# A change to a kernel

A Trainium2 kernel in Tile for eight cores. Each change is traced through the code before it is run; then its result is given, and at the end why.

## The inputs

From the reference program:

~~~python
D_MODEL = 1024
BATCH = 1
SEQ = 2048
DEPTH = 1
GRID_W = 64
Q_BLOCK = 128
ROPE_THETA = 10000.0
EPS = 1e-6
D_MIX = D_MODEL
A_HEAD_DIM = 64
A_WIDTH = D_MIX // 2
A_HEADS = A_WIDTH // A_HEAD_DIM
A_KV_HEADS = 2
B_WIDTH = D_MIX - A_WIDTH
B_V_HEAD_DIM = 128
B_HEADS = B_WIDTH // B_V_HEAD_DIM
B_NOPE_DIM = 64
B_ROPE_DIM = 32
B_QK_DIM = B_NOPE_DIM + B_ROPE_DIM
B_Q_RANK = 384
B_KV_RANK = 256
_SIZES = (
    A_WIDTH,
    A_KV_HEADS * A_HEAD_DIM,
    A_KV_HEADS * A_HEAD_DIM,
    A_WIDTH,
    B_Q_RANK,
    B_KV_RANK,
    B_ROPE_DIM,
    B_WIDTH,
)
N_IN = int(sum(_SIZES))
_SPLITS = tuple(int(v) for v in np.cumsum(_SIZES)[:-1])
kernel_name = "hybrid_gqa_mla_parallel_groups"
_drawn_inputs = setup_float32
def setup_float32(seed: int = 0) -> dict:
    key = jax.random.key(0)
    ks = jax.random.split(key, 16)
    f32 = jnp.float32
    def w(k, shape, fan_in):
        return jax.random.normal(k, shape, f32) * (fan_in ** -0.5)
    def gain(k, shape):
        return 1.0 + 0.02 * jax.random.normal(k, shape, f32)
    return {
        "x": jax.random.normal(ks[0], (BATCH, SEQ, D_MODEL), f32),
        "norm_in": gain(ks[1], (DEPTH, D_MODEL)),
        "w_in": w(ks[2], (DEPTH, D_MODEL, N_IN), D_MODEL),
        "a_q_norm": gain(ks[3], (DEPTH, A_HEAD_DIM)),
        "a_k_norm": gain(ks[4], (DEPTH, A_HEAD_DIM)),
        "b_cq_norm": gain(ks[5], (DEPTH, B_Q_RANK)),
        "b_ckv_norm": gain(ks[6], (DEPTH, B_KV_RANK)),
        "w_uq": w(ks[7], (DEPTH, B_Q_RANK, B_HEADS * B_QK_DIM), B_Q_RANK),
        "w_ukv": w(ks[8], (DEPTH, B_KV_RANK, B_HEADS * (B_NOPE_DIM + B_V_HEAD_DIM)), B_KV_RANK),
        "b_q_norm": gain(ks[9], (DEPTH, B_QK_DIM)),
        "b_k_norm": gain(ks[10], (DEPTH, B_QK_DIM)),
        "w_out": w(ks[11], (DEPTH, D_MIX, D_MODEL), D_MIX),
    }
def setup_float32(seed=0):
    import zlib
    import numpy as np
    out = dict(_drawn_inputs(seed))
    spreads = {}
    factors = {'norm_in': 8.0,
     'a_q_norm': 8.0,
     'a_k_norm': 8.0,
     'b_cq_norm': 8.0,
     'b_ckv_norm': 8.0,
     'b_q_norm': 8.0,
     'b_k_norm': 8.0}
    for name, (base, spread) in spreads.items():
        noise = np.random.default_rng([zlib.crc32(name.encode()), seed]).standard_normal(out[name].shape)
        drawn = base * np.exp(spread * noise) if base else spread * noise
        out[name] = __import__('jax').numpy.asarray(drawn.astype(out[name].dtype))
    for name, factor in factors.items():
        out[name] = (out[name] * factor).astype(out[name].dtype)
    return out
def setup_inputs():
    return {k: jnp.asarray(v).astype(jnp.bfloat16) for k, v in setup_float32(0).items()}
~~~

## The kernel

This version passes the check below.

~~~python
import numpy as np
import concourse.bass as bass
import concourse.tile as tile
from concourse import mybir
from concourse.libnrt import PhysicalAddress, get_dma_mask_from_physical, logical_to_physical_core_id
F32 = mybir.dt.float32
F16 = mybir.dt.float16
BF16 = mybir.dt.bfloat16
AF = mybir.ActivationFunctionType
ALU = mybir.AluOpType
AX = mybir.AxisListType
S = 2048
D = 1024
EPS = 1e-6
NH = 8
NB = 4
GRID_W = 64
VW = 2 * 65 + 4 * 129
def input_shard_spec():
    return {"x": (None, ("core_a", "core_b", "hbm"), None)}
def _rope_tables():
    def tab(dim):
        half = dim // 2
        inv = 1.0 / (10000.0 ** (np.arange(0, half, 2, dtype=np.float64) / half))
        tok = np.arange(S)
        row = (tok // GRID_W)[:, None] * inv[None, :]
        col = (tok % GRID_W)[:, None] * inv[None, :]
        c = np.concatenate([np.cos(row), np.cos(row), np.cos(col), np.cos(col)], 1)
        s = np.concatenate([-np.sin(row), np.sin(row), -np.sin(col), np.sin(col)], 1)
        return c, s
    ca, sa = tab(64)
    cb, sb = tab(32)
    t = np.concatenate([ca, sa, cb, sb], 1).astype(np.float32)
    return t.reshape(8, 2, 128, 192).transpose(0, 2, 1, 3).copy()
def kernel(tc, ins, outs):
    from contextlib import ExitStack
    with ExitStack() as es:
        _kernel(tc, ins, outs, es)
def _kernel(tc, ins, outs, es):
    nc = tc.nc
    groups = [list(range(8))]
    rope_d = nc.inline_tensor(_rope_tables().reshape(8 * 128, 384), name="rope_tab")
    id_d = nc.inline_tensor(np.eye(128, dtype=np.float16), name="ident16")
    import ml_dtypes
    idb_d = nc.inline_tensor(np.eye(128).astype(ml_dtypes.bfloat16), name="identb16")
    x, w_in, w_uq, w_ukv, w_out, out = ins["x"], ins["w_in"], ins["w_uq"], ins["w_ukv"], ins["w_out"], outs[0]
    cst = es.enter_context(tc.tile_pool(name="cst", bufs=1))
    wk = es.enter_context(tc.tile_pool(name="wk", bufs=2))
    ps = es.enter_context(tc.tile_pool(name="ps", bufs=1, space=bass.MemoryType.PSUM))
    PSB = {"s": 3, "p1": 2, "am": 3}
    def drop(tl):
        held_am.discard(slot_of[tl[:].name][1])
    held_am = set()
    def bank(tag, shape=(128, 512), dt=F32, hold=False):
        if tag == "am":
            i = min((k for k in range(3) if k not in held_am), key=lambda k: slots[tag][k])
            tl = ps.tile(list(shape), dt, name="bk_am", tag=f"am{i}", bufs=1)
            if hold:
                held_am.add(i)
        else:
            tl = ps.tile(list(shape), dt, name="bk_" + tag, tag=tag, bufs=PSB[tag])
            i = min(range(PSB[tag]), key=lambda k: slots[tag][k])
        nm = tl[:].name
        slots[tag][i] += 0.01
        last_use[nm] = slots[tag][i] + 0.06
        slot_of[nm] = (tag, i)
        return tl
    nc.scalar.preload_act_table_set("natural_log_exp_and_others")
    es.enter_context(tc.manual_schedule())
    free = {"pe": 0.6, "act": 0.2, "dve": 0.2, "pool": 0.5, "dma": 1.2}
    writes = {}
    last_use = {}
    stage_end = [0.0]
    def region(ap):
        pitch, n = ap.ap[0]
        off = ap.offset if isinstance(ap.offset, int) else 0
        ext = sum((c - 1) * abs(st) for st, c in ap.ap[1:]) + 1
        p0, f0 = off // pitch, off % pitch
        return p0, p0 + n, f0, f0 + ext
    def ready(ap):
        r, t = region(ap), 0.0
        for q, e in writes.get(ap.name, ()):
            if e > t and r[0] < q[1] and q[0] < r[1] and r[2] < q[3] and q[2] < r[3]:
                t = e
        return t
    def wrote(ap, e):
        w = writes.setdefault(ap.name, [])
        w.append((region(ap), e))
        if len(w) > 96:
            del w[0]
    def cols(ap):
        n = 1
        for d in ap.shape[1:]:
            n *= d
        return n
    class _Q:
        def __init__(self, eng, key):
            self._e, self._k = eng, key
        def __getattr__(self, nm):
            fn = getattr(self._e, nm)
            key = self._k
            def call(*args, **kw):
                aps = [v for v in list(args) + list(kw.values()) if isinstance(v, bass.AP)]
                outs_ = [aps[0]] + [kw[k] for k in ("accum_out",) if k in kw]
                ins_ = [v for v in aps if all(v is not o for o in outs_)]
                n = max(cols(v) for v in aps[:2])
                psum = any(v.name.startswith("bk_") for v in aps)
                wide = psum or any(v.dtype == F32 for v in aps)
                if key == "pe":
                    n = cols(kw["rhs"]) if "rhs" in kw else 128
                    d = 0.0
                elif key == "act":
                    d = 0.05 + n * 0.836e-3 + (0.093 if "accum_out" in kw else 0.0) + (0.135 if "bias" in kw and not isinstance(kw["bias"], float) else 0.0)
                elif key == "dve":
                    d = 0.068 + n * (1.042e-3 if wide else 0.522e-3)
                else:
                    d = 0.1 + n * (0.85e-3 if nm == "memset" else 2.1e-3)
                t = free[key]
                for v in ins_:
                    t = max(t, ready(v) + (0.07 if key == "pe" else 0.12))
                for v in outs_:
                    t = max(t, last_use.get(v.name, 0.0) if key == "pe" else 0.0)
                if key == "pe":
                    k = int((t - 0.6) / 3.41)
                    d = n * (0.513e-3 if tick.get(k - 1, 0) >= 3060 else 0.83e-3)
                    tick[k] = tick.get(k, 0) + n
                free[key] = e = t + d
                for v in outs_:
                    wrote(v, e)
                for v in aps:
                    if v.name in slot_of:
                        tag, i = slot_of[v.name]
                        slots[tag][i] = max(slots[tag][i], e)
                stage_end[0] = max(stage_end[0], e)
                return fn(*args, **kw)
            return call
    tick = {}
    slots = {k: [0.0] * v for k, v in PSB.items()}
    slot_of = {}
    V_, A_, P_, T_ = _Q(nc.vector, "dve"), _Q(nc.scalar, "act"), _Q(nc.gpsimd, "pool"), _Q(nc.tensor, "pe")
    SY_ = nc.sync
    def dma_in(dst, src, dur, after=-1.0):
        free["dma"] = max(free["dma"], after + 1.4) + dur
        wrote(dst, free["dma"] + 0.95)
        return SY_.dma_start(out=dst, in_=src)
    xb = cst.tile([128, 2, D], BF16, name="xb")
    gi = cst.tile([8, 128], BF16, name="gi")
    gm = cst.tile([5, 128], BF16, name="gm")
    ident = cst.tile([128, 128], F16, name="ident")
    identb = cst.tile([128, 128], BF16, name="identb")
    nc.scalar.dma_start(out=gi[:], in_=ins["norm_in"][0, :].rearrange("(j p) -> j p", p=128))
    nc.scalar.dma_start(out=identb[:], in_=idb_d[:, :])
    for t in range(2):
        dma_in(xb[:, t, :], x[0, t * 128:(t + 1) * 128, :], 0.8)
    W = cst.tile([128, 8, 2464], BF16, name="W")
    wv = w_in[0].rearrange("(j p) n -> p j n", p=128)
    def load_w(a, b, after=-1.0):
        for j in range(8):
            wrote(W[:, j, a:b], max(free["dma"], after + 1.4) + (b - a) * 0.0062 + 0.95)
        free["dma"] = max(free["dma"], after + 1.4) + (b - a) * 0.0062
        return nc.sync.dma_start(out=W[:, :, a:b], in_=wv[:, :, a:b])
    pid = nc.gpsimd.partition_id()
    rope = cst.tile([128, 2, 192], F32, name="rope")
    nc.gpsimd.dma_start(out=rope[:].rearrange("p t f -> p (t f)"), in_=rope_d[bass.ds(pid * 128, 128), :])
    nc.gpsimd.dma_start(out=gm[0:2, :], in_=ins["b_ckv_norm"][0, :].rearrange("(j p) -> j p", p=128))
    nc.gpsimd.dma_start(out=gm[2:5, :], in_=ins["b_cq_norm"][0, :].rearrange("(j p) -> j p", p=128))
    grow = cst.tile([1, 128], BF16, name="grow")
    growb = cst.tile([1, 192], BF16, name="growb")
    nc.scalar.dma_start(out=grow[:, 64:128], in_=ins["a_k_norm"][:, :])
    nc.scalar.dma_start(out=grow[:, 0:64], in_=ins["a_q_norm"][:, :])
    free["dma"] += 0.2
    load_w(512, 768)
    free["dma"] += 0.6
    load_w(0, 256)
    load_w(256, 512)
    nc.sync.dma_start(out=ident[:], in_=id_d[:, :])
    free["dma"] += 0.2
    nc.sync.dma_start(out=growb[:, 96:192], in_=ins["b_k_norm"][:, :])
    nc.sync.dma_start(out=growb[:, 0:96], in_=ins["b_q_norm"][:, :])
    load_w(1664, 1952)
    wukv = cst.tile([128, 2, 768], BF16, name="wukv")
    dma_in(wukv[:], w_ukv[0].rearrange("(j p) n -> p j n", p=128), 1.2)
    wuq = cst.tile([128, 3, 384], BF16, name="wuq")
    wo = cst.tile([128, 8, D], BF16, name="wo")
    KA = cst.tile([128, 8, 2, 256], F16, name="KA")
    KB = cst.tile([128, 8, 4, 256], F16, name="KB")
    VA = cst.tile([128, 8, 2, 130], BF16, name="VA")
    VB = cst.tile([128, 8, 2, 516], BF16, name="VB")
    kaS = cst.tile([64, 2, 256], F16, name="kaS")
    kbS = cst.tile([96, 4, 256], F16, name="kbS")
    vaS = cst.tile([128, 2, 130], BF16, name="vaS")
    vbS = cst.tile([128, 2, 516], BF16, name="vbS")
    QA = cst.tile([128, 8, 256], F16, name="QA")
    QB = cst.tile([128, 4, 256], F16, name="QB")
    SG = cst.tile([128, 2, D], F32, name="SG")
    ZA = [cst.tile([128, 2, 128], F16, name=f"ZA{i}") for i in range(2)]
    ZB = [cst.tile([128, 128], F16, name=f"ZB{i}") for i in range(2)]
    ones1 = cst.tile([1, 128], BF16, name="ones1")
    epsb = cst.tile([128, 1], F32, name="epsb")
    ONES = float(np.array([0x3C003C00], np.uint32).view(np.float32)[0])
    wz = cst.tile([128, 512], BF16, name="wz")
    V_.memset(wz[:].bitcast(F32), 0.0)
    V_.memset(epsb[:], EPS)
    def warm(n, c=512):
        pwz = bank("p1" if n > 4 else "am")
        for _ in range(n):
            T_.matmul(pwz[:, 0:c], lhsT=wz[:, 0:128], rhs=wz[:, 0:c], start=True, stop=True)
    warm(8)
    V_.memset(KA[64:128].rearrange("p a b c -> p (a b c)").bitcast(F32), ONES)
    V_.memset(ones1[:], 1.0)
    V_.memset(QA[64:128].rearrange("p a b -> p (a b)").bitcast(F32), 0.0)
    for t in range(2):
        V_.memset(vaS[:, t, :].rearrange("p (k c) -> p k c", c=65)[:, :, 64:65], -1.0)
        V_.memset(vbS[:, t, :].rearrange("p (k c) -> p k c", c=129)[:, :, 128:129], -1.0)
    def fill(ap, val):
        P_.memset(ap.bitcast(F32), val)
    cc_cm = tc.collective(replica_groups=groups, shared_outs=[KA[0:64], VA[:], VB[:], KB[0:96]], sems=4)
    cc = cc_cm.__enter__()
    sm = cc.sems
    def bcast(i, dst, src, pat):
        free["dma"] = max(free["dma"], ready(src) + 0.6) + (1.46, 1.48, 5.87, 4.37)[i]
        wrote(dst, free["dma"] + 0.35)
        return cc.remote_dma_broadcast_einops(dst, src, remote_sem=sm[i], repeat="R p f -> S p R f")
    xT = cst.tile([128, 2, 8, 128], F16, name="xT")
    gcol = cst.tile([128, 13], F32, name="gcol")
    gt = cst.tile([128, 320], F32, name="gt")
    pg = bank("s", (128, 8), BF16)
    ssx = cst.tile([128, 2], F32, name="ssx")
    rx = cst.tile([128, 2], F32, name="rx")
    lnx = cst.tile([128, 2], F32, name="lnx")
    rxs = {n: cst.tile([128, 2], F32, name=f"rx{n}") for n in (64, 256, 384)}
    nrx = cst.tile([128, 2], F32, name="nrx")
    pxt = [bank("am" if i < 3 else "s", (128, 4, 128), BF16) for i in range(4)]
    def sqx(t):
        junk = wk.tile([128, D], BF16, name="junk", tag="junk")
        A_.activation(junk[:], xb[:, t, :], AF.Square, accum_out=ssx[:, t:t + 1])
    sqx(0)
    sqx(1)
    T_.transpose(pg[:], gi[:], identb[0:8, 0:8])
    V_.tensor_copy(gcol[:, 0:8], pg[:])
    for i in range(4):
        t, j0 = i // 2, 4 * (i % 2)
        for j in range(4):
            T_.transpose(pxt[i][:, j, :], xb[:, t, (j0 + j) * 128:(j0 + j + 1) * 128], identb[:])
        if i != 1:
            V_.tensor_tensor(xT[:, t, j0:j0 + 4, :], pxt[i][:], gcol[:, j0:j0 + 4].unsqueeze(2).to_broadcast([128, 4, 128]), op=ALU.mult)
        else:
            for j in range(4):
                A_.activation(xT[:, 0, 4 + j, :], pxt[1][:, j, :], AF.Copy, scale=gcol[:, 4 + j:5 + j])
    T16 = cst.tile([128, 2, 4, 2, 96], F16, name="T16")
    def mk_tables(idx, goff, n, rdim, coff):
        no = n - rdim
        if no:
            P_.tensor_copy(T16[:, :, idx, 0, 0:no], gt[:, goff:goff + no].unsqueeze(1).to_broadcast([128, 2, no]))
        P_.tensor_tensor(T16[:, :, idx, 0, no:n], rope[:, :, coff:coff + rdim],
                         gt[:, goff + no:goff + n].unsqueeze(1).to_broadcast([128, 2, rdim]), op=ALU.mult)
        c = rdim // 4
        for a in range(2):
            for b in range(2):
                o = (2 * a + b) * c
                so = goff + no + (2 * a + 1 - b) * c
                P_.tensor_tensor(T16[:, :, idx, 1, no + o:no + o + c], rope[:, :, coff + rdim + o:coff + rdim + o + c],
                                 gt[:, so:so + c].unsqueeze(1).to_broadcast([128, 2, c]), op=ALU.mult)
    A_.activation(lnx[:], ssx[:], AF.Ln, bias=epsb[:], scale=1.0 / D)
    A_.activation(rx[:], lnx[:], AF.Exp, scale=-0.5)
    for n in (64, 256, 384):
        V_.tensor_scalar_mul(rxs[n][:], rx[:], float(1.0 / np.sqrt(n)))
    V_.tensor_scalar_mul(lnx[:], lnx[:], -0.5)
    V_.tensor_scalar_mul(nrx[:], rx[:], -1.0)
    def proj(ap, t, a, b):
        for j in range(8):
            T_.matmul(ap, lhsT=xT[:, t, j, :], rhs=W[:, j, a:b], start=(j == 0), stop=(j == 7), skip_group_check=True)
    def proj_g(ap, t, a, b):
        for j in range(8):
            T_.matmul(ap, lhsT=xT[:, t, j, :], rhs=W[:, j, a:b], start=(j == 0), stop=(j == 7), skip_group_check=True)
            if j % 2:
                yield "h"
    def rstd(ss, n, tag):
        r = wk.tile([128, n], F32, name="rstd", tag=tag)
        A_.activation(r[:], ss, AF.Ln, bias=epsb[:])
        A_.activation(r[:], r[:], AF.Exp, scale=-0.5)
        return r
    def norm_rope(src, H, Dh, rdim, idx, t, o, rr, fast=False, sb=False, sqt=None, done=None):
        no = Dh - rdim
        hs = None if sb else "h"
        sq = wk.tile([128, H, Dh], F32, name="sq", tag="sq")[:] if sqt is None else sqt.rearrange("p (h d) -> p h d", h=H)
        A_.activation(sq, src, AF.Square, scale=rxs[64][:, t:t + 1] if rr else float(Dh ** -0.5))
        yield hs, 1.2
        ss = wk.tile([128, H], F32, name="ss", tag="ss")
        V_.tensor_reduce(ss[:], sq, axis=AX.X, op=ALU.add)
        yield hs, 1.4
        r = wk.tile([128, H], F32, name="rq", tag="rq")
        A_.activation(r[:], ss[:], AF.Ln, bias=epsb[:])
        if rr:
            A_.activation(r[:], r[:], AF.Exp, scale=-0.5, bias=lnx[:, t:t + 1])
        else:
            A_.activation(r[:], r[:], AF.Exp, scale=-0.5)
        yield hs, 1.2
        E_ = V_ if fast else P_
        qn = wk.tile([128, H, Dh], F16, name="qn", tag="qn")
        (P_ if sb else V_).tensor_tensor(qn[:], src, r[:].unsqueeze(2).to_broadcast([128, H, Dh]), op=ALU.mult)
        if done is not None:
            done()
        yield None, (0.3 if sb else 1.0)
        E_.tensor_tensor(o, qn[:], T16[:, t, idx, 0, 0:Dh].unsqueeze(1).to_broadcast([128, H, Dh]), op=ALU.mult)
        t2 = wk.tile([128, H, rdim], F16, name="t2", tag="t2")
        t2v = t2[:].rearrange("p h (a b c) -> p h a b c", a=2, b=2)
        qv = qn[:, :, no:Dh].rearrange("p h (a b c) -> p h a b c", a=2, b=2)
        Ts = T16[:, t, idx, 1, no:Dh].rearrange("p (a b c) -> p a b c", a=2, b=2)
        for b in range(2):
            E_.tensor_tensor(t2v[:, :, :, b, :], qv[:, :, :, 1 - b, :], Ts[:, :, b, :].unsqueeze(1).to_broadcast([128, H, 2, rdim // 4]), op=ALU.mult)
        E_.tensor_tensor(o[:, :, no:Dh], o[:, :, no:Dh], t2[:], op=ALU.add)
        yield None, (1.3 if fast else 3.2)
    def run(g):
        for _ in g:
            pass
    def qa_half(t, g, src, fast=False):
        qo = wk.tile([128, 4, 64], F16, name="qo", tag="qo")
        yield from norm_rope(src.rearrange("p (h d) -> p h d", h=4), 4, 64, 64, 0, t, qo[:], True, fast, not fast)
        pt = bank("am", (64, 4, 128), F16)
        for h in range(4):
            T_.transpose(pt[:, h, :], qo[:, h, :], ident[:])
        if fast:
            V_.tensor_copy(QA[0:64, 4 * g:4 * g + 4, t * 128:(t + 1) * 128], pt[:])
        else:
            A_.copy(QA[0:64, 4 * g:4 * g + 4, t * 128:(t + 1) * 128], pt[:])
        yield None
    pA = bank("s", (128, 2, 256))
    for t in range(2):
        proj(pA[:, t, :], t, 512, 768)
    pg2 = bank("s", (128, 128))
    T_.matmul(pg2[:], lhsT=ones1[:], rhs=grow[:], start=True, stop=True)
    pqa = bank("p1", (128, 256))
    proj(pqa[:], 0, 0, 256)
    kv4 = pA[:].rearrange("p t (h d) -> p t h d", d=64)
    sqk = wk.tile([128, 2, 2, 64], F32, name="sqk", tag="sqk")
    for t in range(2):
        A_.activation(sqk[:, t], kv4[:, t, 0:2, :], AF.Square, scale=rxs[64][:, t:t + 1])
    A_.copy(gt[:, 64:128], pg2[:, 64:128])
    A_.activation(gt[:, 0:64], pg2[:, 0:64], AF.Copy, scale=0.125)
    mk_tables(1, 64, 64, 64, 0)
    mk_tables(0, 0, 64, 64, 0)
    gq0 = qa_half(0, 0, pqa[:], True)
    next(gq0)
    ssk = wk.tile([128, 2, 2], F32, name="ssk", tag="ssk")
    V_.tensor_reduce(ssk[:], sqk[:], axis=AX.X, op=ALU.add)
    next(gq0)
    rk = wk.tile([128, 4], F32, name="rk", tag="rk")
    A_.activation(rk[:], ssk[:].rearrange("p t h -> p (t h)"), AF.Ln, bias=epsb[:])
    for t in range(2):
        A_.activation(rk[:, 2 * t:2 * t + 2], rk[:, 2 * t:2 * t + 2], AF.Exp, scale=-0.5, bias=lnx[:, t:t + 1])
    next(gq0)
    pqb = bank("p1", (128, 256))
    proj(pqb[:], 0, 256, 512)
    kn = wk.tile([128, 2, 2, 64], F16, name="kn", tag="kn")
    V_.tensor_tensor(kn[:], kv4[:, :, 0:2, :], rk[:].rearrange("p (t h) -> p t h", t=2).unsqueeze(3).to_broadcast([128, 2, 2, 64]), op=ALU.mult)
    for t in range(2):
        A_.activation(vaS[:, t, :].rearrange("p (k c) -> p k c", c=65)[:, :, 0:64], kv4[:, t, 2:4, :], AF.Copy, scale=rx[:, t:t + 1])
    q0s = cst.tile([128, 256], F32, name="q0s")
    A_.copy(q0s[:], pqb[:])
    ko = wk.tile([128, 2, 2, 64], F16, name="ko", tag="ko")
    kt2 = wk.tile([128, 2, 2, 64], F16, name="kt2", tag="kt2")
    V_.tensor_tensor(ko[:], kn[:], T16[:, :, 1, 0, 0:64].unsqueeze(2).to_broadcast([128, 2, 2, 64]), op=ALU.mult)
    for a in range(2):
        for b in range(2):
            o, so = (2 * a + b) * 16, (2 * a + 1 - b) * 16
            V_.tensor_tensor(kt2[:, :, :, o:o + 16], kn[:, :, :, so:so + 16],
                             T16[:, :, 1, 1, o:o + 16].unsqueeze(2).to_broadcast([128, 2, 2, 16]), op=ALU.mult)
    V_.tensor_tensor(ko[:], ko[:], kt2[:], op=ALU.add)
    next(gq0)
    next(gq0)
    warm(2)
    ptk = bank("am", (64, 2, 256), F16)
    for t in range(2):
        for h in range(2):
            T_.transpose(ptk[:, h, t * 128:(t + 1) * 128], ko[:, t, h, :], ident[:])
    ka_last = A_.copy(kaS[:], ptk[:])
    pL = [bank("s", (128, 288)) for t in range(2)]
    proj(pL[0][:], 0, 1664, 1952)
    run(gq0)
    proj(pL[1][:], 1, 1664, 1952)
    n0 = bcast(0, KA[0:64].rearrange("p r k t -> p r (k t)"), kaS[:].rearrange("p k t -> p (k t)"), None)
    n1 = bcast(1, VA[:].rearrange("p r t f -> p r (t f)"), vaS[:].rearrange("p t f -> p (t f)"), None)
    DEP = mybir.DependencyInfo(mybir.DependencyClass.Sync, mybir.DependencyReason.DATA)
    i1 = load_w(1280, 1664)
    i2 = dma_in(wuq[:], w_uq[0].rearrange("(j p) n -> p j n", p=128), 0.9)
    i3 = load_w(768, 1280)
    for ii in (i1, i2, i3):
        tc.add_manual_dep(ii.ins, ka_last.ins.name, DEP, reason="loads behind the exchange")
    for z in ZA:
        fill(z[:].rearrange("p a b -> p (a b)"), 0.0)
    ssc = cst.tile([128, 2], F32, name="ssc")
    kr = cst.tile([128, 2, 32], F32, name="kr")
    sskr = cst.tile([128, 2], F32, name="sskr")
    rc = wk.tile([128, 2], F32, name="rc", tag="rc")
    cn = cst.tile([128, 2, 256], F16, name="cn")
    cT = cst.tile([128, 2, 2, 128], F16, name="cT")
    sq4 = cst.tile([128, 2, 4, 64], F32, name="sq4")
    knr = cst.tile([128, 2, 4, 64], F32, name="knr")
    krr = cst.tile([128, 2, 32], F32, name="krr")
    kr2 = cst.tile([128, 2, 32], F32, name="kr2")
    ss4 = cst.tile([128, 2, 4], F32, name="ss4")
    kb = cst.tile([128, 2, 4, 96], F16, name="kb")
    knn = cst.tile([128, 2, 4, 64], F16, name="knn")
    for t in range(2):
        sqc = wk.tile([128, 256], BF16, name="sqc", tag="junk")
        A_.activation(sqc[:], pL[t][:, 0:256], AF.Square, scale=rxs[256][:, t:t + 1], accum_out=ssc[:, t:t + 1])
    A_.activation(rc[:], ssc[:], AF.Ln, bias=epsb[:])
    for t in range(2):
        A_.activation(rc[:, t:t + 1], rc[:, t:t + 1], AF.Exp, scale=-0.5, bias=lnx[:, t:t + 1])
    pg2b = bank("am", (128, 192))
    pg3 = bank("s", (128, 5), BF16)
    T_.matmul(pg2b[:], lhsT=ones1[:], rhs=growb[:], start=True, stop=True)
    T_.transpose(pg3[:], gm[:], identb[0:5, 0:5])
    for t in range(2):
        A_.activation(cn[:, t, :], pL[t][:, 0:256], AF.Copy, scale=rc[:, t:t + 1])
    A_.copy(gcol[:, 8:13], pg3[:])
    A_.activation(gt[:, 128:224], pg2b[:, 0:96], AF.Copy, scale=float(1.0 / np.sqrt(96.0)))
    A_.copy(gt[:, 224:320], pg2b[:, 96:192])
    for t in range(2):
        A_.activation(kr[:, t, :], pL[t][:, 256:288], AF.Copy, scale=rx[:, t:t + 1])
    mk_tables(3, 224, 96, 32, 128)
    def lat():
        ptc = bank("am", (128, 2, 2, 128), F16)
        for t in range(2):
            for j in range(2):
                T_.transpose(ptc[:, t, j, :], cn[:, t, j * 128:(j + 1) * 128], ident[:])
        for j in range(2):
            A_.activation(cT[:, :, j, :], ptc[:, :, j, :], AF.Copy, scale=gcol[:, 8 + j:9 + j])
        yield None, 1.0
        for t in range(2):
            for i in range(2):
                pu = bank("am", (128, 384))
                for j in range(2):
                    T_.matmul(pu[:], lhsT=cT[:, t, j, :], rhs=wukv[:, j, i * 384:(i + 1) * 384], start=(j == 0), stop=(j == 1))
                puv = pu[:].rearrange("p (h d) -> p h d", h=2)
                A_.activation(sq4[:, t, 2 * i:2 * i + 2, :], puv[:, :, 0:64], AF.Square, scale=float(96.0 ** -0.5))
                vb_last = A_.copy(vbS[:, t, 258 * i:258 * (i + 1)].rearrange("p (k c) -> p k c", c=129)[:, :, 0:128], puv[:, :, 64:192])
                A_.copy(knr[:, t, 2 * i:2 * i + 2, :], puv[:, :, 0:64])
                yield None, 0
        i2 = load_w(1952, 2464)
        tc.add_manual_dep(i2.ins, vb_last.ins.name, DEP, reason="load behind the exchange")
        for t in range(2):
            sq3 = wk.tile([128, 32], F32, name="sq3", tag="sq3")
            A_.activation(sq3[:], kr[:, t, :], AF.Square, scale=float(96.0 ** -0.5), accum_out=sskr[:, t:t + 1])
        n2 = bcast(2, VB[:].rearrange("p r t f -> p r (t f)"), vbS[:].rearrange("p t f -> p (t f)"), None)
        P_.tensor_tensor(krr[:], kr[:], T16[:, :, 3, 0, 64:96], op=ALU.mult)
        for a in range(2):
            for b in range(2):
                o, so = (2 * a + b) * 8, (2 * a + 1 - b) * 8
                P_.tensor_tensor(kr2[:, :, o:o + 8], kr[:, :, so:so + 8], T16[:, :, 3, 1, 64 + o:64 + o + 8], op=ALU.mult)
        P_.tensor_tensor(krr[:], krr[:], kr2[:], op=ALU.add)
        fill(QB[96:128].rearrange("p a b -> p (a b)"), 0.0)
        mk_tables(2, 128, 96, 32, 128)
        yield "d", 0
        V_.tensor_reduce(ss4[:], sq4[:], axis=AX.X, op=ALU.add)
        V_.tensor_tensor(ss4[:], ss4[:], sskr[:].unsqueeze(2).to_broadcast([128, 2, 4]), op=ALU.add)
        yield None, 1.2
        r4 = rstd(ss4[:].rearrange("p t h -> p (t h)"), 8, "r4")
        r4v = r4[:].rearrange("p (t h) -> p t h", t=2)
        yield None, 0.9
        V_.tensor_tensor(knn[:], knr[:], r4v.unsqueeze(3).to_broadcast([128, 2, 4, 64]), op=ALU.mult)
        P_.tensor_tensor(kb[:, :, :, 64:96], krr[:].unsqueeze(2).to_broadcast([128, 2, 4, 32]), r4v.unsqueeze(3).to_broadcast([128, 2, 4, 32]), op=ALU.mult)
        V_.tensor_tensor(kb[:, :, :, 0:64], knn[:], T16[:, :, 3, 0, 0:64].unsqueeze(2).to_broadcast([128, 2, 4, 64]), op=ALU.mult)
        fill(KB[96:128].rearrange("p a b c -> p (a b c)"), ONES)
        yield None, 1.6
        for t in range(2):
            pt3 = bank("am", (96, 4, 128), F16)
            for h in range(4):
                T_.transpose(pt3[:, h, :], kb[:, t, h, :], ident[:])
            kb_last = A_.copy(kbS[:, :, t * 128:(t + 1) * 128], pt3[:])
            yield None, 0
        n3 = bcast(3, KB[0:96].rearrange("p r k t -> p r (k t)"), kbS[:].rearrange("p k t -> p (k t)"), None)
        i3 = dma_in(wo[:], w_out[0].rearrange("(j p) n -> p j n", p=128), 6.4)
        for ii in (i3,):
            tc.add_manual_dep(ii.ins, kb_last.ins.name, DEP, reason="loads behind the exchange")
        cc.wait_inc(sm[2], n2, acquire=[VB[:]])
        cc.wait_inc(sm[3], n3, acquire=[KB[0:96]])
        cc_cm.__exit__(None, None, None)
        yield None
    cc.wait_inc(sm[0], n0, acquire=[KA[0:64]])
    cc.wait_inc(sm[1], n1, acquire=[VA[:]])
    y = {}
    sscq = cst.tile([128, 2], F32, name="sscq")
    def cq_path(t, fast=False):
        pc = bank("am", (128, 384), hold=True)
        yield from proj_g(pc[:], t, 1280, 1664)
        A_.activation(wk.tile([128, 384], BF16, name="sqcq", tag="junk")[:], pc[:], AF.Square, scale=rxs[384][:, t:t + 1],
                      accum_out=sscq[:, t:t + 1])
        r = wk.tile([128, 1], F32, name="rcq", tag="rcq")
        A_.activation(r[:], sscq[:, t:t + 1], AF.Ln, bias=epsb[:])
        A_.activation(r[:], r[:], AF.Exp, scale=-0.5, bias=lnx[:, t:t + 1])
        cqn = wk.tile([128, 384], F16, name="cqn", tag="cqn")
        A_.activation(cqn[:], pc[:], AF.Copy, scale=r[:, 0:1])
        drop(pc)
        yield None, 2.2
        pt2 = bank("am", (128, 3, 128), F16)
        for j in range(3):
            T_.transpose(pt2[:, j, :], cqn[:, j * 128:(j + 1) * 128], ident[:])
        cqT = wk.tile([128, 3, 128], F16, name="cqT", tag="cqT")
        for j in range(3):
            A_.activation(cqT[:, j, :], pt2[:, j, :], AF.Copy, scale=gcol[:, 10 + j:11 + j])
        yield "a", 1.1
        pu = bank("am", (128, 384), hold=True)
        for j in range(3):
            T_.matmul(pu[:], lhsT=cqT[:, j, :], rhs=wuq[:, j, :], start=(j == 0), stop=(j == 2))
        yield "h"
        qo = wk.tile([128, 4, 96], F16, name="qbo", tag="qbo")
        yield from norm_rope(pu[:].rearrange("p (h d) -> p h d", h=4), 4, 96, 32, 2, t, qo[:], False, fast, done=lambda: drop(pu))
        pt = bank("am", (96, 4, 128), F16)
        for h in range(4):
            T_.transpose(pt[:, h, :], qo[:, h, :], ident[:])
        A_.copy(QB[0:96, :, t * 128:(t + 1) * 128], pt[:])
        yield "a"
    def gate(t, i):
        pgt = bank("am", hold=True)
        yield from proj_g(pgt[:], t, 768 if i == 0 else 1952, 1280 if i == 0 else 2464)
        gs = wk.tile([128, 512], F32, name="gs", tag="gs", bufs=3)
        yield "h", 0.3
        V_.tensor_scalar(gs[:], pgt[:], nrx[:, t:t + 1], 80.0, op0=ALU.mult, op1=ALU.min)
        drop(pgt)
        yield None, 1.8
        e = wk.tile([128, 512], F32, name="ge", tag="ge")
        A_.activation(e[:], gs[:], AF.Exp)
        yield None
        A_.activation(e[:], e[:], AF.Ln, bias=1.0)
        yield None
        A_.activation(e[:], e[:], AF.Exp, scale=-1.0)
        P_.tensor_tensor(SG[:, t, i * 512:(i + 1) * 512], gs[:], e[:], op=ALU.mult)
        yield None
    units = []
    for t in range(2):
        units += [("A", t, g) for g in range(4)] + [("B", t, h) for h in range(4)]
    mx = {}
    def p1_seq():
        for u, (kind, t, g) in enumerate(units):
            for uu, nm in ((2, "q0b"), (4, "kb"), (4, "cq0"), (8, "qa1"), (12, "cq1")):
                if u == uu:
                    need(nm)
            H = 2 if kind == "A" else 1
            mx[u] = wk.tile([128, H, 4], F32, name="mx", tag="mx" + kind)
            for h in range(H):
                for c in range(4):
                    pb = bank("p1")
                    if kind == "A":
                        T_.matmul(pb[:], lhsT=QA[:, 2 * g + h, t * 128:(t + 1) * 128], rhs=KA[:, 2 * c:2 * c + 2, g // 2, :], start=True, stop=True)
                    else:
                        T_.matmul(pb[:], lhsT=QB[:, g, t * 128:(t + 1) * 128], rhs=KB[:, 2 * c:2 * c + 2, g, :], start=True, stop=True)
                    V_.tensor_reduce(mx[u][:, h, c:c + 1], pb[:], axis=AX.X, op=ALU.max)
                    if h == H - 1 and c == 3:
                        z = (ZA if kind == "A" else ZB)[u % 2]
                        if kind == "A":
                            V_.tensor_reduce(z[:, :, 64:65].rearrange("p h o -> p (h o)"), mx[u][:], axis=AX.X, op=ALU.max, negate=True)
                        else:
                            V_.tensor_reduce(z[:, 96:97], mx[u][:, 0, :], axis=AX.X, op=ALU.max, negate=True)
                    yield u
            pend.append([u, free["dve"] + 0.1])
    pend = []
    done = set()
    def p1_fin(u):
        kind, t, g = units[u]
        pm = bank("am")
        z = (ZA if kind == "A" else ZB)[u % 2]
        if kind == "A":
            for h in range(2):
                T_.matmul(pm[:, h * 128:(h + 1) * 128], lhsT=z[:, h, :], rhs=ident[:], start=True, stop=True)
            A_.copy(QA[64:65, 2 * g:2 * g + 2, t * 128:(t + 1) * 128], pm[64:65, 0:256].rearrange("p (h q) -> p h q", h=2))
        else:
            T_.matmul(pm[:, 0:128], lhsT=z[:], rhs=ident[:], start=True, stop=True)
            A_.copy(QB[96:97, g, t * 128:(t + 1) * 128], pm[96:97, 0:128])
        done.add(u)
    gen = p1_seq()
    p1_over = [False]
    pulls = [0]
    ends, tot = [], 0
    for kind, t, g in units:
        tot += 8 if kind == "A" else 4
        ends.append(tot)
    wants = {ends[1]: ("q0b",), ends[3]: ("kb", "cq0"), ends[7]: ("qa1",), ends[11]: ("cq1",)}
    def fin_z(now=False):
        if pend and (now or p1_over[0] or pend[0][1] <= free["pe"]):
            p1_fin(pend.pop(0)[0])
    def pull():
        if not p1_over[0]:
            try:
                next(gen)
                pulls[0] += 1
            except StopIteration:
                p1_over[0] = True
    def p1_stall():
        return min(slots["p1"]) - free["pe"]
    def may_pull(n):
        if p1_over[0]:
            return False
        if pulls[0] in ends and any(e[0] in wants.get(pulls[0], ()) for e in jobs):
            return False
        if pulls[0] > n + 8 + 6:
            return False
        return p1_stall() < 0.15
    def must_pull(n):
        m = min(n + 3, len(steps) - 1)
        return not p1_over[0] and pulls[0] < ends[steps[m][0]]
    def S_(u, j):
        kind, t, g = units[u]
        sp = bank("s")
        P = wk.tile([128, 4, 128], BF16, name="P", tag="P", bufs=4)
        if kind == "A":
            for tt in range(2):
                T_.matmul(sp[:, tt * 256:(tt + 1) * 256], lhsT=KA[:, j, g // 2, tt * 128:(tt + 1) * 128], rhs=QA[:, 2 * g:2 * g + 2, t * 128:(t + 1) * 128], start=True, stop=True)
        else:
            for i in range(4):
                r, tt = (j * 4 + i) // 2, i % 2
                T_.matmul(sp[:, i * 128:(i + 1) * 128], lhsT=KB[:, r, g, tt * 128:(tt + 1) * 128], rhs=QB[:, g, t * 128:(t + 1) * 128], start=True, stop=True)
        A_.activation(P[:].rearrange("p h q -> p (h q)"), sp[:], AF.Exp)
        return P
    accs = {}
    yn = cst.tile([128, D], F32, name="yn")
    def PV(u, j, P):
        kind, t, g = units[u]
        if j == 0:
            accs[u] = bank("am", hold=True)
        acc = accs[u]
        for i in range(4):
            if kind == "A":
                tt, h = i // 2, i % 2
                T_.matmul(acc[:, h * 65:(h + 1) * 65], lhsT=P[:, i, :], rhs=VA[:, j, tt, (g // 2) * 65:(g // 2 + 1) * 65],
                          start=(j == 0 and i == 0), stop=(j == 7 and tt == 1), skip_group_check=True)
            else:
                kt = j * 4 + i
                T_.matmul(acc[:, 0:129], lhsT=P[:, i, :], rhs=VB[:, kt // 2, kt % 2, g * 129:(g + 1) * 129],
                          start=(kt == 0), stop=(kt == 15), skip_group_check=True)
    def fin_unit(u):
        kind, t, g = units[u]
        acc = accs[u]
        if t:
            need(f"g{t}{0 if kind == 'A' else 1}")
        if t not in y:
            y[t] = cst.tile([128, D], BF16, name=f"y{t}")
        rcp = wk.tile([128, 4], F32, name="rcp", tag="rcp")
        if kind == "A":
            av = acc[:, 0:130].rearrange("p (h c) -> p h c", c=65)
            V_.reciprocal(rcp[:, 0:2], av[:, :, 64])
            o = g * 128
            yt = wk.tile([128, 2, 64], F32, name="yt", tag="yt") if t else yn[:, o:o + 128].rearrange("p (h d) -> p h d", h=2)
            V_.tensor_tensor(yt[:] if t else yt, av[:, :, 0:64], rcp[:, 0:2].unsqueeze(2).to_broadcast([128, 2, 64]), op=ALU.mult)
            if t:
              P_.tensor_tensor(y[t][:, o:o + 128], yt[:].rearrange("p h d -> p (h d)"), SG[:, t, o:o + 128], op=ALU.mult)
        else:
            V_.reciprocal(rcp[:, 0:1], acc[:, 128:129])
            o = 512 + g * 128
            if t == 0:
              V_.tensor_scalar_mul(yn[:, o:o + 128], acc[:, 0:128], rcp[:, 0:1])
            else:
              V_.scalar_tensor_tensor(y[t][:, o:o + 128], acc[:, 0:128], rcp[:, 0:1], SG[:, t, o:o + 128], op0=ALU.mult, op1=ALU.mult)
    fin0 = fin_unit
    def fin_unit(u):
        fin0(u)
        drop(accs[u])
    yT = {}
    def y_tr(t, j0, j1):
        if t not in yT:
            yT[t] = cst.tile([128, 8, 128], BF16, name=f"yT{t}")
        pt = bank("am", (128, j1 - j0, 128), BF16)
        for j in range(j0, j1):
            T_.transpose(pt[:, j - j0, :], y[t][:, j * 128:(j + 1) * 128], identb[:])
        A_.copy(yT[t][:, j0:j1, :], pt[:])
    obs = {}
    def o_add(t, i, po):
        if t not in obs:
            obs[t] = cst.tile([128, D], BF16, name=f"ob{t}")
        V_.tensor_tensor(obs[t][:, i * 512:(i + 1) * 512], po[:], xb[:, t, i * 512:(i + 1) * 512], op=ALU.add)
    def exchange(t):
        OB = W[:, :, t * D:(t + 1) * D]
        ov = out[0].rearrange("(r t p) f -> p r t f", r=8, t=2)
        with tc.collective(replica_groups=groups, shared_outs=[OB], sems=2) as c2:
            ns = []
            for i in range(2):
                ns.append(c2.remote_dma_broadcast_einops(OB[:, :, i * 512:(i + 1) * 512], obs[t][:, i * 512:(i + 1) * 512], remote_sem=c2.sems[i], repeat="R p f -> S p R f"))
            for i in range(2):
                c2.wait_inc(c2.sems[i], ns[i], acquire=[OB[:, :, i * 512:(i + 1) * 512]])
                for q in range(2):
                    nc.sync.dma_start(out=ov[:, 4 * q:4 * q + 4, t, i * 512:(i + 1) * 512], in_=OB[:, 4 * q:4 * q + 4, i * 512:(i + 1) * 512])
    fin_cc = []
    def open_last():
        cm = tc.collective(replica_groups=groups, shared_outs=[W[:, :, D:2 * D]], sems=2)
        fin_cc.append((cm, cm.__enter__()))
    def last_exchange():
        OB = W[:, :, D:2 * D]
        cm, c2 = fin_cc[0]
        ov = out[0].rearrange("(r t p) f -> p r t f", r=8, t=2)
        for arm in tc.SwitchCoreId([mybir.EngineType.Pool, mybir.EngineType.SP]):
            me = arm.logical % 8
            phys = [logical_to_physical_core_id(arm.logical - me + r, arm.node_id_4) for r in range(8)]
            masks = [get_dma_mask_from_physical(phys[r], phys[0]) for r in range(8)]
            if me == 0:
                c2.wait_entry_barrier(synchronizes=[OB])
                total = sum(bin(m).count("1") for m in masks[1:])
                for i in range(2):
                    sl = slice(i * 512, (i + 1) * 512)
                    nc.sync.dma_start(out=ov[:, 0, 1, sl], in_=obs[1][:, sl])
                for i in range(2):
                    sl = slice(i * 512, (i + 1) * 512)
                    c2.wait_inc(c2.sems[i], total, acquire=[OB[:, 1:8, sl]])
                    nc.sync.dma_start(out=ov[:, 1:4, 1, sl], in_=OB[:, 1:4, sl])
                    nc.sync.dma_start(out=ov[:, 4:8, 1, sl], in_=OB[:, 4:8, sl])
            else:
                dst = PhysicalAddress.from_phys(phys[0], node_id=arm.node_id_4)
                for i in range(2):
                    sl = slice(i * 512, (i + 1) * 512)
                    c2.remote_dma(OB[:, me, sl], obs[1][:, sl], remote_sem=c2.sems[i], pid=dst.pnc, routing_id=dst.rid, dma_engine_mask=masks[me])
        cm.__exit__(None, None, None)
    def out0():
        need("g00")
        need("g01")
        for i in range(4):
            P_.tensor_tensor(y[0][:, i * 256:(i + 1) * 256], yn[:, i * 256:(i + 1) * 256], SG[:, 0, i * 256:(i + 1) * 256], op=ALU.mult)
            yield None
        yield None, 2.0
        y_tr(0, 0, 4)
        yield None
        y_tr(0, 4, 8)
        yield "a", 1.2
        for i in range(2):
            po = bank("am", hold=True)
            for j in range(8):
                T_.matmul(po[:], lhsT=yT[0][:, j, :], rhs=wo[:, j, i * 512:(i + 1) * 512], start=(j == 0), stop=(j == 7))
                if j % 2:
                    yield "h"
            o_add(0, i, po)
            drop(po)
            yield "a"
        exchange(0)
        yield
        yield
        open_last()
        yield
    def q1_job():
        pq = bank("am", hold=True)
        yield from proj_g(pq[:], 1, 0, 512)
        q1s = SG[:, 1, 0:512]
        y[1] = cst.tile([128, D], BF16, name="y1")
        A_.copy(q1s, pq[:])
        drop(pq)
        yield "d", 0.3
        qo = y[1][:, 0:512].bitcast(F16).rearrange("p (h d) -> p h d", h=8)
        yield from norm_rope(q1s.rearrange("p (h d) -> p h d", h=8), 8, 64, 64, 0, 1, qo, True, False, True, SG[:, 1, 512:1024])
        yield None, 2.4
        for g in range(2):
            pt = bank("am", (64, 4, 128), F16)
            for h in range(4):
                T_.transpose(pt[:, h, :], qo[:, 4 * g + h, :], ident[:])
            A_.copy(QA[0:64, 4 * g:4 * g + 4, 128:256], pt[:])
            yield None, 0
    jobs = [("q0b", qa_half(0, 1, q0s[:])), ("kb", lat()), ("cq0", cq_path(0, True)), ("qa1", q1_job()), ("g00", gate(0, 0)),
            ("cq1", cq_path(1)), ("g01", gate(0, 1)), ("g10", gate(1, 0)), ("g11", gate(1, 1))]
    state = {nm: (None if nm in ("kb", "q0b") else "a") for nm, _ in jobs}
    turn = [0]
    due = {}
    first = {"kb": ("", cn[:, 1, :]), "q0b": ("", q0s[:]), "cq0": ("", W[:, 7, 1280:1664]), "g00": ("", W[:, 7, 768:1280]), "g10": ("", W[:, 7, 768:1280]),
             "g01": ("kb", W[:, 7, 1952:2464]), "g11": ("kb", W[:, 7, 1952:2464])}
    def step_job(e):
        stage_end[0] = 0.0
        try:
            r = next(e[1])
            state[e[0]] = r[0] if isinstance(r, tuple) else r
            due[e[0]] = 0.0 if isinstance(r, tuple) and r[1] == 0 else stage_end[0] + 0.1
        except StopIteration:
            state[e[0]] = None
            jobs.remove(e)
    def work():
        held = any(state.get(e[0]) == "h" for e in jobs)
        now = free["pe"] if done else max(free["pe"], min(slots["p1"]))
        for e in jobs[:4]:
            if e[0] not in due and e[0] in first:
                if any(f[0] == first[e[0]][0] for f in jobs):
                    continue
                due[e[0]] = ready(first[e[0]][1])
            if state.get(e[0]) == "d" and 0 not in done:
                continue
            if state.get(e[0]) != "h" and min(slots["am"][k] for k in range(3) if k not in held_am) > now + 0.1:
                continue
            if not (held and state.get(e[0]) == "a") and due.get(e[0], 0.0) <= now + 0.1:
                step_job(e)
                return True
        return False
    def need(name):
        if any(e[0] == name for e in jobs):
            for e in list(jobs):
                while e in jobs and state.get(e[0]) == "h":
                    step_job(e)
            for e in list(jobs):
                while e in jobs and e[0] == name:
                    step_job(e)
    for z in ZB:
        fill(z[:], 0.0)
    steps = [(u, j) for u, (kind, t, g) in enumerate(units) for j in range(8 if kind == "A" else 4)]
    while 0 not in done:
        if pend:
            while pend[0][1] > free["pe"] and work():
                pass
            fin_z(True)
        elif min(slots["p1"]) > free["pe"] + 0.1 and work():
            pass
        else:
            pull()
    LAG = 2
    Ps = {}
    po1 = [None, None]
    tail, tail2 = [], []
    def out1(js):
        for j in js:
            for i in range(2):
                if po1[i] is None:
                    po1[i] = bank("p1")
                    T_.matmul(po1[i][:], lhsT=identb[:], rhs=xb[:, 1, i * 512:(i + 1) * 512], start=True, stop=False, skip_group_check=True)
                T_.matmul(po1[i][:], lhsT=yT[1][:, j, :], rhs=wo[:, j, i * 512:(i + 1) * 512], start=False, stop=(j == 7), skip_group_check=True)
    for n in range(len(steps) + LAG):
        if n < len(steps):
            u, j = steps[n]
            while u not in done:
                if pend:
                    fin_z(True)
                else:
                    pull()
            Ps[n] = S_(u, j)
            fin_z()
            np_, nw = 0, 0
            while True:
                if np_ < 2 and may_pull(n):
                    pull()
                    np_ += 1
                elif nw < 3 and work():
                    nw += 1
                else:
                    break
            if np_ == 0 and (must_pull(n) or pulls[0] < n + 9):
                pull()
        else:
            work()
        if n >= LAG:
            u, j = steps[n - LAG]
            PV(u, j, Ps.pop(n - LAG))
            kind, t, g = units[u]
            if j == (7 if kind == "A" else 3):
                fin_unit(u)
                if u == 7:
                    jobs.append(("out0", out0()))
                    state["out0"] = None
                if t == 1:
                    tail.append((g, g + 1, n) if kind == "A" else (4 + g, 5 + g, n))
        if p1_over[0] and n < len(steps):
            if tail2 and n >= tail2[0][2] + 2:
                a, b, m = tail2.pop(0)
                out1(range(a, b))
            if tail and n >= tail[0][2] + 2:
                a, b, m = tail.pop(0)
                y_tr(1, a, b)
                tail2.append((a, b, n))
    while tail:
        a, b, m = tail.pop(0)
        y_tr(1, a, b)
        tail2.append((a, b, 0))
    for a, b, m in tail2:
        out1(range(a, b))
    obs[1] = cst.tile([128, D], BF16, name="ob1")
    A_.copy(obs[1][:, 0:512], po1[0][:])
    V_.tensor_copy(obs[1][:, 512:1024], po1[1][:])
    last_exchange()
~~~

## The check

Each version is built for the chip and then run in the instruction-level simulator with its race detector on. The run must end, and the outputs must be finite and agree with the reference within bounds. A version can fail by a data race, a semaphore race, a deadlock, NaN or inf, wrong values, a read of memory that it has not written, or a refusal by the build. The simulator fills memory that was never written with NaN and refuses most reads of bytes that still belong to an earlier tile. Tile gives a tile its slot at its first write; tiles of one tag take their slots in the order in which the code first writes them, while other ready work may be reordered; a deadlock over slots is found when the kernel is built. The race detector takes semaphore waits and drains, with what follows from them, as order. Queue order serves between TensorE's matmuls and transposes, except in the row-tile case below; on another engine it does not order a compute instruction's write after an earlier compute instruction's read, whatever the distance. It also counts as data races, when nothing orders them, two engines on one PSUM bank and 32-partition quadrant, reads included; two matmuls from different row tiles of one tiling mode into one bank and quadrant; and two Pool instructions in which different Q7 cores both read or both write the same 16 partitions, the cores being counted from each operand's start partition. A wait on an engine's compute instruction covers its earlier compute instructions. Most reads of SBUF or PSUM bytes last written under another tensor's name are refused, padding included.

## Change 1, to the kernel above

~~~diff
--- before.py
+++ after.py
@@ -737,13 +737,14 @@
     def q1_job():
         pq = bank("am", hold=True)
         yield from proj_g(pq[:], 1, 0, 512)
-        q1s = SG[:, 1, 0:512]
+        q1t = cst.tile([128, 2, 512], F32, name="q1t")
+        q1s = q1t[:, 0, :]
         y[1] = cst.tile([128, D], BF16, name="y1")
         A_.copy(q1s, pq[:])
         drop(pq)
         yield "d", 0.3
         qo = y[1][:, 0:512].bitcast(F16).rearrange("p (h d) -> p h d", h=8)
-        yield from norm_rope(q1s.rearrange("p (h d) -> p h d", h=8), 8, 64, 64, 0, 1, qo, True, False, True, SG[:, 1, 512:1024])
+        yield from norm_rope(q1s.rearrange("p (h d) -> p h d", h=8), 8, 64, 64, 0, 1, qo, True, False, True, q1t[:, 1, :])
         yield None, 2.4
         for g in range(2):
             pt = bank("am", (64, 4, 128), F16)
@@ -751,8 +752,8 @@
                 T_.transpose(pt[:, h, :], qo[:, 4 * g + h, :], ident[:])
             A_.copy(QA[0:64, 4 * g:4 * g + 4, 128:256], pt[:])
             yield None, 0
-    jobs = [("q0b", qa_half(0, 1, q0s[:])), ("kb", lat()), ("cq0", cq_path(0, True)), ("qa1", q1_job()), ("g00", gate(0, 0)),
-            ("cq1", cq_path(1)), ("g01", gate(0, 1)), ("g10", gate(1, 0)), ("g11", gate(1, 1))]
+    jobs = [("q0b", qa_half(0, 1, q0s[:])), ("kb", lat()), ("cq0", cq_path(0, True)), ("g00", gate(0, 0)), ("g01", gate(0, 1)), ("g10", gate(1, 0)), ("qa1", q1_job()),
+            ("cq1", cq_path(1)), ("g11", gate(1, 1))]
     state = {nm: (None if nm in ("kb", "q0b") else "a") for nm, _ in jobs}
     turn = [0]
     due = {}
~~~

### Trace

1. The hunks in diff order.
 - `q1_job`: a new tile `q1t`, `[128, 2, 512]` F32, in pool `cst` (bufs=1, its own tag). `q1s` moves from `SG[:, 1, 0:512]` to `q1t[:, 0, :]`.
 - The `norm_rope` call: the square scratch `sqt` moves from `SG[:, 1, 512:1024]` to `q1t[:, 1, :]`.
 - `jobs`: `g00`, `g01` and `g10` now stand before `qa1`; `cq1` and `g11` follow. No semaphore, PSUM tag or matmul index changes.

2. Writers of `q1t`. `A_.copy(q1s, pq[:])` fills half 0 with 512 F32 columns. `A_.activation(sq, src, AF.Square, ...)` fills half 1, viewed as 8×64, before `V_.tensor_reduce(ss[:], sq, ...)` reads it. Then `P_.tensor_tensor(qn[:], src, ...)` reads half 0 in SBUF, which is legal for Pool. Every read follows a write under the name `q1t`; this closes.

3. Does `g10` before `qa1` destroy scratch data? `gate(1, 0)` ends with `P_.tensor_tensor(SG[:, t, i * 512:(i + 1) * 512], gs[:], e[:], ...)`, thus `SG[:, 1, 0:512]`. The old `q1s` was those same bytes, and a later `A_.copy(q1s, ...)` would have overwritten the gate. With `q1t` no line of `q1_job` names `SG`, so that fault closes.

4. Job order. `work()` scans `jobs[:4]`: at first `q0b`, `kb`, `cq0`, `g00`. For `g01`, `first` gives `("kb", W[:, 7, 1952:2464])`, and it is skipped while `kb` is in `jobs`; so `load_w(1952, 2464)` is written earlier. `need("qa1")` at unit 8 steps jobs in state "h" first, then runs `qa1` to its end. The first unit with t=1 therefore sees `y[1]` and `QA[0:64, :, 128:256]`. `need("g00")` and `need("g10")` return at once if those jobs have ended.

5. Can all three `am` banks be held, leaving `min` over an empty set? A gate holds `pgt` through states "h" and drops it after its `tensor_scalar`. A job in state "a" is not started while any job is "h", and `need` finishes "h" jobs first. One held accumulator and one job's bank leave one free. Gate scratch `gs` has 3 slots and `ge` 2, each read through by its own gate. This closes.

6. Space: `q1t` adds 2×512×4 = 4096 bytes per partition. `cst` before the change, in bytes:
 - `xb` 4096, `gi`/`gm`/`ident`/`identb` 1024, `W` 39424, `rope` 1536, `grow`+`growb` 640, `wukv` 3072, `wuq` 2304, `wo` 16384: 68480.
 - `KA` 8192, `KB` 16384, `VA` 4160, `VB` 16512, the four staging tiles 5656: 119384.
 - `QA` 4096, `QB` 2048, `SG` 8192, `ZA` 1024, `ZB` 512, `ones1`+`epsb`+`wz` 1284: 136540.
 - `xT` 4096, `gcol`+`gt`+the statistics 1388, `T16` 3072, `q0s` 1024: 146120.
 - Latent tiles (`ssc` to `knn`) 9520, `sscq` 8: 155648.
 - `yn` 4096, `y0`/`y1` 4096, `yT0`/`yT1` 4096, `ob0`/`ob1` 4096: 172032.

7. `wk`, largest tile per tag times bufs: junk 4096, r4 64, sq 3072, ss+rq 128, qn 2048, t2 2048, qo 1024, sqk 2048, ssk+rk 64, kn+ko+kt2 3072, rc 16, sq3 256, rcq 8, cqn+cqT+qbo 4608, gs 6144, ge 4096, mx 96, P 4096, rcp 32, yt 1024: 38040 together. The total before is 210072; after, 214168.

8. What is the limit? The Trainium skill's SBUF page gives 224 KiB active less 16 KiB of descriptor scratch, about 208 KiB = 212992. The kernel before fits with 2920 bytes to spare, less some padding of its many 8-byte tiles. After, it is 1176 bytes over before any padding. Does some tile go away to pay for it? `SG` keeps its 8192 bytes for the gates, and the `sq` tag keeps 1536×2 because `cq_path` passes no `sqt`. `q1t` has its own tag with one slot, so it shares with no other tag. Nothing offsets the 4096 bytes.

9. Weighing: dataflow, job order and bank holding all close, and the former `SG` hazard is removed properly. The one fault is space: the pools ask for 214168 bytes per partition against about 212992. It is met at allocation, on every schedule, before any simulation. The remaining doubt is that the page states the limit as approximate. The forecast is a refusal by the build for lack of SBUF space.

Verdict before the run: the build refuses it (chance of passing: 14 in 100).

### Result

The version was refused by the build.

~~~text
ValueError: Not enough space for pool "wk" with 37.375 kb per partition, max_allocated=0 in MemoryType.SB. There was 35.53125 kb per partition left
Pool allocated at kernel.py:61
~~~

## Trying a fix

Steps 6 to 8 found this fault. Pool "wk" asks for 37.375 kb where 35.53125 kb is left: 1.84375 kb, or 1888 bytes, short. Of the 4096 bytes of `q1t`, the square scratch takes 2048; `SG[:, 1, 512:1024]`, which `g10` never writes, can hold it again.

~~~diff
--- before.py
+++ after.py
@@ -738,6 +738,6 @@
         pq = bank("am", hold=True)
         yield from proj_g(pq[:], 1, 0, 512)
-        q1t = cst.tile([128, 2, 512], F32, name="q1t")
-        q1s = q1t[:, 0, :]
+        q1t = cst.tile([128, 512], F32, name="q1t")
+        q1s = q1t[:]
         y[1] = cst.tile([128, D], BF16, name="y1")
         A_.copy(q1s, pq[:])
@@ -745,5 +745,5 @@
         yield "d", 0.3
         qo = y[1][:, 0:512].bitcast(F16).rearrange("p (h d) -> p h d", h=8)
-        yield from norm_rope(q1s.rearrange("p (h d) -> p h d", h=8), 8, 64, 64, 0, 1, qo, True, False, True, q1t[:, 1, :])
+        yield from norm_rope(q1s.rearrange("p (h d) -> p h d", h=8), 8, 64, 64, 0, 1, qo, True, False, True, SG[:, 1, 512:1024])
         yield None, 2.4
         for g in range(2):
~~~

Halving `q1t` frees 2048 bytes against 1888 missing, leaving 160. The early gate `g10` keeps its half of `SG` untouched, because `q1s` stays in `q1t`. Only `g11` writes the shared half; it stands behind `qa1`, which starts first and squares and reduces long before the last stage of `g11`. The new job order has not yet been simulated, so a hidden race or slot deadlock remains the main risk. Chance of passing: 83 in 100.

The patched version passed the check.

The pass confirms that both pools now fit and that the new job order runs clean in the simulator; the patched version was not run on a chip. The patch cures the shortage. It gives up half of the separate tile: the squares again borrow `SG`, so `g11` must stay behind that use. "Only `g11` writes the shared half" is false: `q1_job` writes its squares there too; `g11` is the only gate that does.

## Why change 1 failed

All SBUF pools open at the same time must fit together in the space of one partition; by the message pool `wk` asks for more than was left, and the Trainium skill's SBUF page puts the usable space at about 208 KiB. Before the change, the margin left after `wk` protected the kernel, since `q1_job` borrowed both halves of `SG[:, 1]` and needed no tile of its own.

On a chip. The build refuses this version, so no program exists and nothing reaches a chip.

The trace in hindsight. Step 8 decided it, on the sums of steps 6 and 7, which recount correctly: 172032 bytes raw for `cst` before the change and 38040 for `wk`. The message's figure for `wk` is 232 bytes more, exactly what rounding each small slot up to 32 bytes adds (`ssk`, `rk`, `rc`, `rcq`, the B-side `mx`, `rcp`).

The raw excess of 1176 became a shortage of 1888. Rounding explains 232 in `wk` and 320 in `cst`; the last 160, taken against exactly 212992, are not attributed by printed lines. The result settles step 9's doubt about the approximate limit. The failing version never ran, so the order and bank arguments of steps 3 to 5, and step 2 for half 0 of `q1t`, were first exercised by the patched version; half 1 was never run. It keeps the job order and the tile for `q1s`, but not the separate scratch for the squares.

To carry over. When a change adds an SBUF slot, such as a tile of its own for scratch that used to borrow a live buffer, add up all SBUF pools open at the same time per partition, rounding each slot up to a multiple of 32 bytes, before trusting the dataflow. Borrowing only the half that no gate moved ahead of the borrower writes can save the space.
